# A change to a kernel

A Trainium2 kernel in raw Bass. Each change is traced through the code before it is run; then its result is given, and at the end why.

## The inputs

From the reference program:

~~~python
D_MODEL = 1024
BATCH = 1
SEQ = 256
DEPTH = 1
DEC_BATCH = 8
DEC_SEQ = 4
PAST_LEN = 256
PAGE_SIZE = 128
N_HEADS = 8
HEAD_DIM = D_MODEL // N_HEADS
N_KV_HEADS = 2
GROUP = N_HEADS // N_KV_HEADS
N_IDX_HEADS = 8
IDX_DIM = 64
TOPK_MAX = 256
Q_BLOCK = 128
D_CONV = D_MODEL
CONV_WIDTH = 31
N_SUBKEYS = 128
N_EXPERTS = N_SUBKEYS * N_SUBKEYS
PEER_HEADS = 8
PEER_KEY_DIM = 256
PEER_HALF = PEER_KEY_DIM // 2
PEER_TOPK = 16
PEER_CHUNK = 256
N_ADA = 6
EPS = 1e-6
NEG_INF = -1e30
SPLITS = (N_HEADS * HEAD_DIM, N_KV_HEADS * HEAD_DIM, N_KV_HEADS * HEAD_DIM,
          N_IDX_HEADS * IDX_DIM, IDX_DIM, N_IDX_HEADS, 2 * D_CONV, 2 * D_MODEL)
D_IN = sum(SPLITS)
F32 = jnp.float32
kernel_name = 'dsa_conformer_peer_adaln_decode_step'
~~~

The reference program's inputs, by name, type and shape:

~~~text
x_prompt: float32 [1, 256, 1024]
x_sample: float32 [8, 4, 1024]
cache_k: float32 [20, 128, 2, 128]
cache_v: float32 [20, 128, 2, 128]
cache_idx_k: float32 [20, 128, 64]
state_conv: float32 [8, 30, 1024]
page_table: int32 [8, 2]
c_prompt: float32 [1, 1024]
c_sample: float32 [8, 1024]
w_ada: float32 [1024, 6144]
b_ada: float32 [6144]
g_norm1: float32 [1024]
g_norm2: float32 [1024]
w_in: float32 [1024, 6216]
g_q: float32 [128]
g_k: float32 [128]
w_o_attn: float32 [1024, 1024]
w_dw: float32 [31, 1024]
b_dw: float32 [1024]
ln_g: float32 [1024]
ln_b: float32 [1024]
w_conv_out: float32 [1024, 1024]
w_out: float32 [1024, 1024]
w_q_peer: float32 [1024, 2048]
sub_keys1: float32 [128, 128]
sub_keys2: float32 [128, 128]
u_emb: float32 [16384, 1024]
v_emb: float32 [16384, 1024]
~~~

## The kernel

This version passes the check below. Parts that the changes do not touch are left out, as marked.

~~~python
from contextlib import ExitStack
import numpy as np
import concourse.bass as bass
from concourse import mybir
P = 128
D = 1024
KC = D // P
TP, NSEQ, TD = 256, 8, 4
TS = NSEQ * TD
T = TP + TS
NQ = TP // P
NT = NQ + 1
NG = 1 + NSEQ
H, KV = 8, 2
HG = H // KV
IH, ID = 8, 64
CW = 31
LEFT = CW - 1
PAGE, NPAGES = 128, 2
PAST = PAGE * NPAGES
PROMPT_TOPK = TP // 4
SAMPLE_TOPK = (PAST + TD) // 4
NSUB, PH, PTOP = 128, 8, 16
EPS = 1e-6
NEG = -1e30
TAKEN = -3e38
R = 4
ADA_COLS = 512
NGRP = 6 * D // ADA_COLS
NFIRST = 2 * D // ADA_COLS
CG = ADA_COLS // P
QK_SCALE = P ** -0.5
IDX_SCALE = ID ** -0.5
HEAD_SCALE = IH ** -0.5
VW = KV * P + IH
CONV = [(kind, k) for k in range(KC) for kind in ("conv_a", "conv_g")]
LINEAR = (CONV[:12] + [("ki", 0)] + [("qi", n) for n in range(4)] + CONV[12:]
# ... lines 38 to 42 left out
TILE, NLIN = {}, NFIRST * R
# ... lines 44 to 46 left out
NTILES = NLIN + 2 * NSUB
FIRST = [2, 0, 3, 1]
CW_ADA = 32
def spread(keys, start, each, every=1):
    out, n = [], start
    for i, key in enumerate(keys):
        out.append(key)
        if i % every == every - 1 and n < start + each:
            g, s = NFIRST + n // R, n % R
            if s == 1 and g > NFIRST:
                out.append(("turn", g - 1))
            out.append(("ada", g, s))
            n += 1
    assert n == start + each
    return out
HEAD = LINEAR[:LINEAR.index(("gate_a", 0))]
# ... lines 63 to 65 left out
HEAD = spread(HEAD, 0, 16, 2)
GATE_A = spread([("gate_a", n) for n in range(KC)], 16, 8)
GATE_B = [("gate_b", n) for n in range(KC)]
MERGE = []
for n in range(KC):
    MERGE += [("ada", NGRP - 2 + n // R, n % R), ("conv_out", n)]
    if n == 0:
        MERGE.append(("turn", NGRP - 3))
    if n == 4:
        MERGE.append(("turn", NGRP - 2))
REST = [("turn", NGRP - 1)] + [(kind, n) for kind, m in (("attn_out", KC), ("out", KC), ("peer_q", 2 * PH))
                               for n in range(m)]
PLAN = HEAD + GATE_A + GATE_B + MERGE + REST
def at_of(key):
    return TILE[key[:2]] + key[2] if key[0] == "ada" else TILE[key]
POS = {("ada", g, s): i * R + s for i, g in enumerate(FIRST) for s in range(R)}
LOADS = [g * R + s for g in FIRST for s in range(R)]
for key in PLAN:
    if key[0] not in ("v", "turn"):
        POS[key] = len(LOADS)
        LOADS.append(at_of(key))
assert len(LOADS) == NLIN and sorted(LOADS) == list(range(NLIN))
MIXED = TP // 4
BEFORE = 44
SOFTMAX = 20
TURN = BEFORE - R
AFTER = NSUB - MIXED - BEFORE
assert BEFORE % R == 0 and MIXED % R == 0 and AFTER % R == 0 and NSUB % R == 0
NWIDE = 8
assert NWIDE % R == 0 and NWIDE + R <= NFIRST * R
def loaded(pos):
    return 16 * ((pos - NWIDE) // R + 1)
def slot_of(c):
    return (NLIN + c) % R
def loads_before(c):
    return (NLIN + c - NWIDE) // R
BANKED = [key for key in PLAN if key[0] not in ("conv_a", "ada")]
NBANK = 2
BANK = {key: n % NBANK for n, key in enumerate(BANKED)}
ACT_EVAC, n_evac = {}, 0
for key in BANKED:
    if key[0] in ("ki", "qi", "v", "gate_a", "gate_b", "turn", "peer_q"):
        n_evac += 1
        ACT_EVAC[key] = n_evac
# ... lines 110 to 112 left out
STAGES = [("gate_a", "gate_b"), ("conv_out",), ("attn_out",), ("out",), ("peer_q",)]
CUT = [key for key in PLAN if any(key[0] in kinds for kinds in STAGES)]
QK = [("k", n) for n in range(KV)] + [("q", n) for n in range(H)]
QK_AT = 3
def tokens(t):
    return (slice(t * P, t * P + P), P) if t < NQ else (slice(TP, T), TS)
def build(nc, a):
    f32, f32r, bf16 = mybir.dt.float32, mybir.dt.float32r, mybir.dt.bfloat16
    i32, u32 = mybir.dt.int32, mybir.dt.uint32
    ALU, ACT, AX = mybir.AluOpType, mybir.ActivationFunctionType, mybir.AxisListType
    with ExitStack() as ctx:
        def sb(name, *shape, dt=f32):
            return ctx.enter_context(nc.sbuf_tensor(name, [P] + list(shape), dt))
        def sem(name):
            return ctx.enter_context(nc.semaphore(name))
# ... lines 128 to 131 left out
        NBIG = NSUB * T
        big = sb("big", NBIG)
        with ExitStack() as before_gates:
            def sb_early(name, *shape, dt=f32):
                return before_gates.enter_context(nc.sbuf_tensor(name, [P] + list(shape), dt))
# ... lines 137 to 146 left out
            def __init__(self, tensor, size):
                self.tensor, self.size, self.at = tensor, size, 0
            def take(self, *shape, dt=None):
                n = int(np.prod(shape))
                v = self.tensor[:, self.at:self.at + n]
                self.at += n
                assert self.at <= self.size, (self.at, self.size)
                if dt is not None:
                    v = v.bitcast(dt)
                names = "abcd"[:len(shape)]
                if len(shape) > 1:
                    v = v.rearrange(f"p ({' '.join(names)}) -> p {' '.join(names)}",
                                    **{c: s for c, s in zip(names[1:], shape[1:])})
                return v
# ... lines 161 to 259 left out
        tail.at = NSUB * TP
        rows_a = tail.take(2, D)
        rows = [rows_a[:, 0], rows_a[:, 1], big[:, 18 * TP:18 * TP + D]]
        NROW = len(rows)
        s_pick = rows_a[:, 0, 0:3 * PH * PTOP].rearrange("p (w k) -> p w k", w=3).bitcast(u32)
        s_sum = tail.take(D)
        act_odd = tail.take(R, TP)
        NHOT = 4
        parts = sb("parts", 4, TP)
        act = sb("act", 2, T)
        gate2 = sb("gate2", KC, NG)
        hot1 = sb("hot1", NHOT, 2, P, dt=f32r)
        hot2 = sb("hot2", NHOT, P, dt=f32r)
        act_bs = [parts[:, :, :], act_odd]
        pick_at = sb("pick_at", 3, TS, dt=u32)
        pick_gate = pick_at[:, 2].bitcast(f32)
        pick_act = sb("pick_act", TS)
        fold = sb("fold", TS)
        wr = rhs_parts[:, :, :].rearrange("p a n -> p (a n)")[:, 0:4 * TP].rearrange("p (s a t) -> p s a t", a=2, t=TP)
        end = Region(big, NBIG)
        xe = end.take(KC, T)
        ye = end.take(KC, T)
        assert end.at <= 18 * TP
        dtmp = s_sum[:, 0:KC * TS]
        act_dram = nc.dram_tensor("act_dram", [P, NSUB, TP], f32, kind="Internal").ap()
        s_act_dram = nc.dram_tensor("s_act_dram", [NSUB * P * TS, 1], f32, kind="Internal").ap()
        s_act_rows = s_act_dram.rearrange("(c p t) o -> c p (t o)", p=P, t=TS)
        x_dram = nc.dram_tensor("x_dram", [P, KC, T], f32, kind="Internal").ap()
        ps = [ctx.enter_context(nc.psum_tensor(f"ps{b}", [P, 512], f32)) for b in range(8)]
        lin, adab, stb, pa = ps[0:NBANK], ps[2], ps[3], ps[4:8]
        iota_ps = ps[7][:, 0:P]
        tile_loaded = [sem(f"tile_loaded{s}") for s in range(R)]
        wide_loaded = [sem(f"wide_loaded{n}") for n in range(NWIDE)]
        tile_done = sem("tile_done")
        v_done = sem("v_done")
        u_done = sem("u_done")
        bank_done = sem("bank_done")
        o_done = sem("o_done")
        hi_ready = sem("hi_ready")
        lo_ready = sem("lo_ready")
        hi_used = sem("hi_used")
        act_stored = [sem(f"act_stored{s}") for s in range(2)]
        act_loaded = [sem(f"act_loaded{s}") for s in range(2)]
        s_picked = sem("s_picked")
        s_picks_in = sem("s_picks_in")
        s_weighted = sem("s_weighted")
        row_in = [sem(f"row_in{s}") for s in range(NROW)]
        row_zero = sem("row_zero")
        row_summed = sem("row_summed")
        s_folded = sem("s_folded")
        y_half = sem("y_half")
        s_scaled = sem("s_scaled")
        x_stored = sem("x_stored")
        x_loaded = sem("x_loaded")
        rhs_hi = sem("rhs_hi")
        rhs_lo = sem("rhs_lo")
        s_rhs_hi = sem("s_rhs_hi")
        s_rhs_lo = sem("s_rhs_lo")
        lin_hi = sem("lin_hi")
        lin_hi_used = sem("lin_hi_used")
        lin_lo = sem("lin_lo")
        hot_used = sem("hot_used")
        w_hi = sem("w_hi")
        w_lo = sem("w_lo")
        conv_stored = sem("conv_stored")
        mask_in = sem("mask_in")
        c_in = sem("c_in")
        inputs = sem("inputs")
        state_in = sem("state_in")
        conv_staged = sem("conv_staged")
# ... lines 330 to 409 left out
        gelued = sem("gelued")
        weighted = sem("weighted")
        y_out = sem("y_out")
        stored = sem("stored")
        dve_step = sem("dve_step")
        def seq(v, n=TD):
            return v.rearrange("p (b t) -> p b t", t=n)
        block = ctx.enter_context(nc.Block())
        @block.sync
        def _(sp):
            def load(n, slot):
                sp.dma_start(ring[:, slot, :], a["stream"][n]).then_inc(tile_loaded[slot], 16)
# ... lines 422 to 438 left out
            def load_expert(c, n):
                sp.wait_ge(hi_ready, c + 1)
                sp.wait_ge(lo_ready, c + 1)
                sp.dma_start(ring[:, slot_of(n), :],
                             a["stream"][bass.ds(c + (NLIN + R), 1)].rearrange("o p n -> (o p) n"))\
                    .then_inc(tile_loaded[slot_of(n)], 16)
            def u_turn(g):
                for n in range(R):
                    load_expert(g * R + n, n)
                    sp.wait_ge(gelued, g * R + (n + 1))
                    sp.dma_start(act_dram[:, bass.ds(g * R + n, 1), :].rearrange("p o t -> p (o t)"), act[:, n % 2, 0:TP])\
                        .then_inc(act_stored[n % 2], 16)
                    sp.dma_start(s_act_rows[bass.ds(g * R + n, 1)].rearrange("o p t -> (o p) t"), act[:, n % 2, TP:T])\
                        .then_inc(act_stored[n % 2], 16)
            with sp.Fori(0, NSUB // R - 2) as g:
                u_turn(g)
            sp.wait_ge(gate_copied, 2 * MIXED)
            for s in range(2):
                sp.wait_ge(act_stored[s], 32 * (NSUB // 2 - R))
            for b in range(2):
                sp.dma_start(act_bs[b], act_dram[:, b * R:(b + 1) * R, :]).then_inc(act_loaded[b], 16)
            sp.wait_ge(s_picked, 2)
            for q4 in range(4):
                sp.dma_start(pick_at[q4 * TS:(q4 + 1) * TS], s_pick[0:TS, :, q4 * TS:(q4 + 1) * TS])\
                    .then_inc(s_picks_in, 16)
            with sp.Fori(NSUB // R - 2, NSUB // R) as g:
                u_turn(g)
            for s in range(2):
                sp.wait_ge(act_stored[s], 32 * NSUB // 2)
            def v_turn(g, b):
                sp.wait_ge(w_lo, g * R)
                sp.dma_start(act_bs[b], act_dram[:, bass.ds(g * R + R, R), :]).then_inc(act_loaded[b], 16)
                for n in range(R):
                    load_expert(g * R + (NSUB + n), n)
            for n in range(R):
                load_expert(NSUB + n, n)
            with sp.Fori(0, 5) as g2:
                v_turn(g2 * 2 + 1, 0)
                v_turn(g2 * 2 + 2, 1)
            sp.dma_start(xe, x_dram).then_inc(x_loaded, 16)
            with sp.Fori(5, NSUB // (2 * R) - 1) as g2:
                v_turn(g2 * 2 + 1, 0)
                v_turn(g2 * 2 + 2, 1)
            sp.wait_ge(s_scaled, 2)
            for half in range(2):
                ks = slice(half * KC // 2, (half + 1) * KC // 2)
                sp.wait_ge(y_out, ks.stop)
                sp.dma_start(a["yT"][:, ks], ye[:, ks]).then_inc(stored, 16)
            sp.wait_ge(stored, 16 * 6)
        @block.gpsimd
        def _(pool):
            pool.dma_start(pages[0:1, :], a["pages"]).then_inc(pages_in, 16)
            nc.gpsimd.memset(cs, 0.0).then_inc(zeroed, 1)
            nc.gpsimd.memset(ones[:, :], 1.0).then_inc(zeroed, 1)
            nc.gpsimd.memset(eps, EPS).then_inc(zeroed, 1)
            nc.gpsimd.memset(zp[:, :, 0:LEFT], 0.0).then_inc(zeroed, 1)
            nc.gpsimd.memset(pick_head, 0.0).then_inc(zeroed, 1)
            pool.wait_ge(zeroed, 5)
            nc.gpsimd.memset(pick_head[:, len(QK) - 1:len(QK)], 1.0).then_inc(zeroed, 1)
            pool.wait_ge(mod_turned, 2)
            pool.dma_start(v_w, a["v_w"]).then_inc(vw_in, 16)
            for dst, src in ((dist_w, "dist"), (causal_w, "causal")):
                pool.dma_start(dst, a[src]).then_inc(mask_in, 16)
            pool.wait_ge(rhs_hi, KC)
            nc.gpsimd.tensor_tensor(rhs_parts[:, 1], hT[:, :, :].rearrange("p k t -> p (k t)"),
                                    rhs_parts[:, 0].bitcast(f32), ALU.subtract).then_inc(rhs_lo, KC)
            pool.wait_ge(conv_staged, 2)
            pool.dma_start(a["convpT"], staged_p).then_inc(conv_stored, 16)
            pool.dma_start(a["convsT"], staged_s).then_inc(conv_stored, 16)
            def low_tiles(kinds):
                for n, key in enumerate(CUT):
                    if key[0] in kinds:
                        pool.wait_ge(lin_hi, n + 1)
                        if n >= 2:
                            pool.wait_ge(tile_done, POS[CUT[n - 2]] + 1)
                        nc.gpsimd.tensor_tensor(split[:, n % 2, 1], ring[:, POS[key] % R, :],
                                                split[:, n % 2, 0].bitcast(f32), ALU.subtract).then_inc(lin_lo, 1)
            low_tiles(("gate_a",))
            pool.wait_ge(y_prompt, KC)
            pool.wait_ge(y_sample, 1)
            pool.wait_ge(conv_stored, 32)
            nc.gpsimd.memset(s_q, 0.0).then_inc(s_q_zero, 1)
            for dst, src in ((alibi_past, "alibi_past"), (alibi_new[0:TS], "alibi_new"), (own[0:TS], "own")):
                pool.dma_start(dst, a[src]).then_inc(attn_in, 16)
# ... lines 523 to 536 left out
            def cut_low(c, n, used, value=None):
                pool.wait_ge(hi_ready, c + 1)
                if value is not None:
                    pool.wait_ge(used, value)
                nc.gpsimd.tensor_tensor(split[:, n % 2, 1], ring[:, slot_of(n), :], split[:, n % 2, 0].bitcast(f32),
                                        ALU.subtract).then_inc(lo_ready, 1)
            for n in range(R):
                cut_low(n, n, u_done, n - 1 if n >= 2 else None)
            with pool.Fori(1, NSUB // R) as g:
                for n in range(R):
                    cut_low(g * R + n, n, u_done, g * R + (n - 1))
            value_rows = a["stream"].rearrange("c p n -> (c p) n")
            def gather_row(j):
                pool.indirect_dma_start(rows[j % NROW], None, value_rows,
                                        bass.IndirectOffsetOnAxis(ap=pick_at[:, 0, j:j + 1], axis=0))\
                    .then_inc(row_in[j % NROW], 16)
            def gather_score(j):
                pool.indirect_dma_start(pick_act[:, j:j + 1], None, s_act_dram,
                                        bass.IndirectOffsetOnAxis(ap=pick_at[:, 1, j:j + 1], axis=0))\
                    .then_inc(row_in[j % NROW], 16)
            pool.wait_ge(gate_copied, 2 * MIXED)
            nc.gpsimd.memset(s_sum, 0.0).then_inc(row_zero, 1)
            pool.wait_ge(s_picks_in, 64)
            for j in range(2):
                gather_row(j)
            for s in range(2):
                pool.wait_ge(act_stored[s], 32 * NSUB // 2)
            for j in range(TS):
                if j == 2:
                    pool.wait_ge(weighted, 18 + D // TP)
                if j >= NROW:
                    pool.wait_ge(row_summed, j - NROW + 1)
                if j >= 2:
                    gather_row(j)
                gather_score(j)
        @block.scalar
        def _(eng):
            def square_all(src, *ready):
                eng.wait_ge(*ready)
                nc.scalar.activation(xn[:, :, :], src[:, :, :], ACT.Square).then_inc(squares, 1)
            def root(value):
                eng.wait_ge(stats, value)
                nc.scalar.activation(rstd, stb[:, 0:T], ACT.Sqrt, bias=eps, scale=1.0 / D).then_inc(stat_r, 1)
            eng.dma_start(cT, a["cT"]).then_inc(c_in, 16)
            eng.dma_start(x[:, :, :], a["xT"]).then_inc(inputs, 16)
            for dst, src in ((ident[:, :], "ident"), (iota_f, "iota"), (gnorm[:, :, :], "gnorm"), (badaT, "badaT")):
                eng.dma_start(dst, a[src]).then_inc(consts, 16)
            eng.wait_ge(c_in, 16)
            eng.wait_ge(zeroed, 1)
            nc.scalar.activation(cs[:, :, 0:NG], cT, ACT.Sigmoid).then_inc(c_sig, 1)
            square_all(x, inputs, 16)
            eng.wait_ge(zeroed, 6)
            root(1)
            for dst, src in ((staged_s, "stateT"), (wdw, "wdw"), (cvec, "cvec"), (qkg, "qkg")):
                eng.dma_start(dst, a[src]).then_inc(conv_in, 16)
            for i in range(NFIRST):
                eng.wait_ge(tile_done, (i + 1) * R)
                nc.scalar.activation(m_row[:, i], lin[i % 2][:, 0:P], ACT.Copy).then_inc(ada_copied, 1)
            def group_copy(g):
                eng.wait_ge(tile_done, POS["ada", g, R - 1] + 1)
                if g >= NFIRST + 2:
                    eng.wait_ge(group_turned, g - NFIRST - 1)
                nc.scalar.activation(m_row2[:, g % 2], adab[:, 0:P], ACT.Copy).then_inc(ada_copied, 1)
            def turned_copy(g):
                key = ("turn", g)
                eng.wait_ge(group_turned, g - NFIRST + 1)
                nc.scalar.activation(mod[:, g // 2, g % 2 * CG:(g % 2 + 1) * CG],
                                     lin[BANK[key]][:, 0:P].rearrange("p (c g) -> p c g", g=CW_ADA)[:, :, 0:NG],
                                     ACT.Copy).then_inc(act_evac, 1)
            def evac(key, dst, func=ACT.Copy):
                eng.wait_ge(tile_done, POS[key] + 1)
                nc.scalar.activation(dst, lin[BANK[key]][:, 0:T], func).then_inc(act_evac, 1)
            def cut_tile(key):
                n, at = CUT.index(key), POS[key]
                eng.wait_ge(tile_loaded[at % R], loaded(at))
                if n >= 2:
                    eng.wait_ge(lin_hi_used, n - 1)
                    eng.wait_ge(lin_lo, n - 1)
                nc.scalar.activation(split[:, n % 2, 0], ring[:, at % R, :], ACT.Copy).then_inc(lin_hi, 1)
            def cut_rhs(src, ready, each):
                for k in range(KC):
                    if k == 0 or each:
                        eng.wait_ge(ready, max(1, each * (k + 1)))
                    nc.scalar.activation(rhs_parts[:, 0, k * T:(k + 1) * T], src[:, k], ACT.Copy).then_inc(rhs_hi, 1)
            cut_rhs(hT, h_ready, 3)
            eng.wait_ge(conv_in, 64)
            nc.scalar.activation(zs[:, :, :, 0:LEFT], staged_s, ACT.Copy).then_inc(state_in, 1)
            def load_page(n):
                page = eng.value_load(pages[0:1, n:n + 1], min_val=0, max_val=a["cache_k"].shape[0] - 1)
                for dst, src in ((cache_i[0:ID, n], "cache_i"), (cache_i[ID:P, n], "cache_i"),
                                 (cache_k[:, n].rearrange("p v n -> p (v n)"), "cache_k"), (cache_v[:, n], "cache_v")):
                    eng.dma_start(dst, a[src][bass.ds(page, 1)].rearrange("o p n -> (o p) n")).then_inc(cache_in, 16)
            for key in HEAD:
# ... lines 630 to 652 left out
                else:
# ... lines 654 to 658 left out
                    if key == ("q", 3):
                        eng.wait_ge(z_ready, 2 * KC)
                        nc.scalar.activation(staged_s, zs[:, :, :, TD:TD + LEFT], ACT.Copy).then_inc(conv_staged, 1)
                        nc.scalar.activation(staged_p, zp[:, :, TP:TP + LEFT], ACT.Copy).then_inc(conv_staged, 1)
            cut_tile(("gate_a", 1))
            eng.wait_ge(conv_stored, 32)
# ... lines 665 to 691 left out
            for par in range(2):
                cols = slice(par * 128, par * 128 + 128)
                nc.scalar.activation(s_relu[:, :, cols], pa[par][:, 0:256].rearrange("p (m b) -> p m b", m=NPAGES),
                                     ACT.Relu, scale=IDX_SCALE).then_inc(s_relued, 1)
                nc.scalar.activation(n_relu[0:TS, cols], pa[par][0:TS, 256:384], ACT.Relu, scale=IDX_SCALE)\
                    .then_inc(s_relued, 1)
# ... lines 698 to 706 left out
            for n in range(NQ * H + 2):
# ... lines 708 to 720 left out
                if 1 <= n <= NQ * H:
# ... lines 722 to 724 left out
                    if m >= 2:
                        eng.wait_ge(mixed, m - 1)
                    nc.scalar.activation(prT[:, m % 2, 0:keys], pa[2][:, 0:keys], ACT.Copy).then_inc(turned_copied, 1)
                if n >= 2:
                    m = n - 2
# ... lines 730 to 766 left out
            eng.wait_ge(h2_ready, 1)
            nc.scalar.activation(hi_all[:, :, TP:T], h2[:, :, TP:T], ACT.Copy).then_inc(s_rhs_hi, 1)
            for k in range(KC):
                eng.wait_ge(h2_ready, k + 2)
# ... lines 771 to 773 left out
            for n in range(2 * PH):
# ... lines 775 to 777 left out
                if n % 4 == 3:
                    for t in range(NT):
# ... lines 780 to 782 left out
                        nc.scalar.activation(sc[0:rows, t, n - 3:n + 1],
                                             pa[m % 4][0:rows, :].rearrange("p (a b) -> p a b", b=NSUB), ACT.Copy)\
                            .then_inc(pscore_copied, 1)
            def cut_high(c, n, loaded, first=False):
                eng.wait_ge(tile_loaded[slot_of(n)], loaded)
                if not first:
                    eng.wait_ge(hi_used, c - 1)
                    eng.wait_ge(lo_ready, c - 1)
                nc.scalar.activation(split[:, n % 2, 0], ring[:, slot_of(n), :], ACT.Copy).then_inc(hi_ready, 1)
            def gelu(c, n, first=False):
                eng.wait_ge(u_done, c + 1)
                if not first:
                    eng.wait_ge(act_stored[n % 2], 32 * (c // 2))
                nc.scalar.activation(act[:, n % 2], ps[n % 2][:, 0:T], ACT.Gelu_apprx_tanh).then_inc(gelued, 1)
            def first_of(n):
                return 16 * (loads_before(n) + 1)
# ... lines 799 to 801 left out
            for c in range(R):
                cut_high(c + 1, (c + 1) % R, first_of((c + 1) % R) + 16 * ((c + 1) // R), c == 0)
                gelu(c, c, c < 2)
            def turn(g, tokens4):
                for n in range(R):
                    m = (n + 1) % R
                    cut_high(g * R + (n + 1), m, g * 16 + (first_of(m) + 16 * ((n + 1) // R)))
                    eng.wait_ge(u_done, g * R + (n + 1))
                    eng.wait_ge(act_stored[n % 2], g * 64 + 32 * (n // 2))
                    nc.scalar.activation(act[:, n % 2], ps[n % 2][:, 0:T], ACT.Gelu_apprx_tanh).then_inc(gelued, 1)
                    if tokens4:
                        for pair in range(2):
                            eng.wait_ge(hot_used, g * (2 * R) + (2 * (n - BEFORE) + pair + 1))
                            both = ps[2 + 2 * (n % 2) + pair][:, :].rearrange("p (t a i) -> p a i t", t=2, a=2)
                            nc.scalar.activation(gate_mat[:, :, bass.ds(g * (4 * R) + (4 * (n - BEFORE) + 2 * pair), 2)],
                                                 both[:, 0], ACT.Copy).then_inc(gate_high, 1)
            with eng.Fori(1, SOFTMAX // R) as g:
                turn(g, False)
            for t in range(NT):
                rows = tokens(t)[1]
                eng.wait_ge(top_max, t + 1)
                nc.scalar.activation(tv[0:rows, t], tv[0:rows, t], ACT.Exp).then_inc(top_exp, 1)
            with eng.Fori(SOFTMAX // R, TURN // R) as g:
                turn(g, False)
            for n in range(3):
                eng.wait_ge(picks_turned, n + 1)
                nc.scalar.activation(parts[:, n].bitcast(f32r) if n == 2 else parts[:, n], pa[n][:, 0:TP], ACT.Copy)\
                    .then_inc(picks_copied, 1)
            turn(TURN // R, False)
            with eng.Fori(BEFORE // R, (BEFORE + MIXED) // R) as g:
                turn(g, True)
            with eng.Fori((BEFORE + MIXED) // R, NSUB // R) as g:
                turn(g, False)
            def v_turn(g, b, first=False, last=False):
                for n in range(R):
                    eng.wait_ge(weighted, g * R + (n + 1))
                    if not first or n >= 2:
                        eng.wait_ge(o_done, g * R + (n - 1))
                    nc.scalar.activation(wr[:, n % 2, 0], act_bs[b][:, n], ACT.Copy).then_inc(w_hi, 1)
                    m = (n + 1) % R
                    if not (last and n == R - 1):
                        cut_high(g * R + (NSUB + n + 1), m, g * 16 + (first_of(m) + 16 * (NSUB // R + (n + 1) // R)))
            eng.wait_ge(u_done, NSUB)
            v_turn(0, 0, first=True)
            v_turn(1, 1)
            with eng.Fori(1, NSUB // (2 * R) - 1) as g2:
                v_turn(g2 * 2, 0)
                v_turn(g2 * 2 + 1, 1)
            v_turn(NSUB // R - 2, 0)
            v_turn(NSUB // R - 1, 1, last=True)
        @block.vector
        def _(dve):
            V = nc.vector
            steps = [0]
            def step(ins):
                steps[0] += 1
                ins.then_inc(dve_step, 1)
            def settle(back=0):
                dve.wait_ge(dve_step, steps[0] - back)
            def root(n):
                dve.wait_ge(stat_r, n)
                step(V.reciprocal(rstd, rstd))
                settle()
            def over_chunks(v):
                return v.unsqueeze(1).to_broadcast([P, KC, T])
            def wide(v):
                return v.unsqueeze(2).to_broadcast([P, NSEQ, TD])
            dve.wait_ge(c_sig, 1)
            V.tensor_tensor(cs[:, :, 0:NG], cs[:, :, 0:NG], cT, ALU.mult).then_inc(c_silu, 1)
# ... lines 871 to 876 left out
            for half in range(2):
                ks = slice(half * CG, (half + 1) * CG)
                dve.wait_ge(mod_turned, half + 1)
                scale, shift = (pa[half][:, i * P:(i + 1) * P].rearrange("p (c g) -> p c g", g=CW_ADA)[:, :, 0:NG]
                                for i in range(2))
                for which, turned_cols in ((1, scale), (0, shift)):
                    bias = badaT[:, which * KC + half * CG:which * KC + (half + 1) * CG]
                    step(V.tensor_tensor(mod[:, which, ks], turned_cols, bias.unsqueeze(2).to_broadcast([P, CG, NG]),
                                         ALU.add))
                settle(1)
# ... lines 887 to 1029 left out
            def merge_conv(n):
                key = ("conv_out", n)
                dve.wait_ge(tile_done, POS[key] + 1)
                dve.wait_ge(act_evac, ACT_EVAC["gate_b", n])
                V.tensor_tensor(gb[:, n], lin[BANK[key]][:, 0:T], gb[:, n], ALU.mult).then_inc(gated, 1)
            def bias(n):
                t, h = divmod(n, H)
                keys = P * (t + 1)
                slope = 2.0 ** (-8.0 * (h + 1) / H)
                step(V.scalar_tensor_tensor(bias_h[:, n % 2, 0:keys], dist[t], -slope, selb[:, t, 0:keys],
                                            ALU.mult, ALU.add))
# ... lines 1041 to 1097 left out
            def low_rhs(src, stage):
                for k in range(KC):
                    part = slice(k * T, (k + 1) * T)
                    dve.wait_ge(rhs_hi, stage * KC + k + 1)
                    V.tensor_tensor(rhs_parts[:, 1, part], src[:, k], rhs_parts[:, 0, part].bitcast(f32), ALU.subtract)\
                        .then_inc(rhs_lo, 1)
# ... lines 1104 to 1112 left out
            low_rhs(ga, 3)
            dve.wait_ge(act_evac, ACT_EVAC["turn", NGRP - 1])
            later = mod[:, 2:6].rearrange("p a k g -> p (a k) g")
            step(V.tensor_tensor(later, later, badaT[:, 2 * KC:6 * KC].unsqueeze(2).to_broadcast([P, 4 * KC, NG]), ALU.add))
# ... lines 1117 to 1121 left out
            def residual(k, src, gain, xin, dst, tmp, done):
                V.scalar_tensor_tensor(dst[:, k, 0:TP], src[0], gain[:, k, 0:1], xin[:, k, 0:TP],
                                       ALU.mult, ALU.add).then_inc(done, 1)
                V.tensor_tensor(seq(tmp), seq(src[1]), gain[:, k, 1:NG].unsqueeze(2).to_broadcast([P, NSEQ, TD]),
                                ALU.mult).then_inc(done, 1)
                dve.wait_ge(done, 3 * k + 2)
                V.tensor_tensor(dst[:, k, TP:T], tmp, xin[:, k, TP:T], ALU.add).then_inc(done, 1)
                dve.wait_ge(done, 3 * k + 3)
# ... lines 1130 to 1135 left out
            def per_seq(v):
                return v.unsqueeze(3).to_broadcast([P, KC, NSEQ, TD])
# ... lines 1138 to 1163 left out
                def each(fn):
                    for t, n in units:
                        rows = tokens(t)[1]
                        settle(nu - 1)
                        step(fn(rows, t, n))
# ... lines 1169 to 1259 left out
            def one_hot(token, slot):
                col = bass.ds(token, 1)
                V.tensor_scalar(hot2[:, slot], iota_ps, parts[:, 1, col], None, ALU.is_equal)
                return V.scalar_tensor_tensor(hot1[:, slot], iota_ps.unsqueeze(1).to_broadcast([P, 2, P]),
                                              parts[:, 0, col], parts[:, 2:4, col].to_broadcast([P, 2, P]),
                                              ALU.is_equal, ALU.mult)
            def gate_sum(g, pair, odd):
                both = ps[2 + 2 * odd + pair][:, :].rearrange("p (t a i) -> p a i t", t=2, a=2)
                gates = gate_mat[:, :, bass.ds(g * 4 + 2 * pair, 2)]
                dve.wait_ge(gate_high, g * 2 + (pair + 1))
                V.tensor_tensor(gates, both[:, 1], gates, ALU.add).then_inc(gate_copied, 1)
            def token_pairs(g, odd, first=False):
                for pair in range(2):
                    if not first:
                        dve.wait_ge(hot_used, g * 2 + (pair - 1))
                    for j in range(2):
                        last = one_hot(g * 4 + (2 * pair + j), 2 * pair + j)
                    last.then_inc(hot_ready, 1)
                    if not first:
                        gate_sum(g - 1, pair, 1 - odd)
# ... lines 1280 to 1284 left out
            for pair in range(2):
                dve.wait_ge(hot_used, 2 * (MIXED - 1) + pair + 1)
                gate_sum(MIXED - 1, pair, 1)
            dve.wait_ge(gate_copied, 2 * MIXED)
            def weights(g2, b, n):
                dve.wait_ge(act_loaded[b], g2 * 16 + 16)
                V.tensor_tensor(act_bs[b][:, n], act_bs[b][:, n],
                                gate_mat[:, bass.ds(g2 * (2 * R) + (b * R + n), 1)].rearrange("p o t -> p (o t)"),
                                ALU.mult).then_inc(weighted, 1)
            def low(c, b, n):
                dve.wait_ge(w_hi, c + 1)
                V.tensor_tensor(wr[:, n % 2, 1], act_bs[b][:, n], wr[:, n % 2, 0].bitcast(f32), ALU.subtract)\
                    .then_inc(w_lo, 1)
            def value_low(c, n, used, value):
                dve.wait_ge(hi_ready, c + (NSUB + 1))
                dve.wait_ge(used, value)
                V.tensor_tensor(split[:, n % 2, 1], ring[:, slot_of(n), :], split[:, n % 2, 0].bitcast(f32),
                                ALU.subtract).then_inc(lo_ready, 1)
            def scale_pick(j, turn, slot):
                col = bass.ds(j, 1)
                dve.wait_ge(row_in[slot], turn * 32 + 32)
                V.tensor_tensor(pick_act[:, col], pick_act[:, col], pick_gate[:, col], ALU.mult).then_inc(s_weighted, 1)
            def add_row(j, slot):
                dve.wait_ge(s_weighted, j + 1)
                if not isinstance(j, int) or j:
                    dve.wait_ge(row_summed, j)
                V.scalar_tensor_tensor(s_sum, rows[slot], pick_act[:, bass.ds(j, 1)], s_sum, ALU.mult, ALU.add)\
                    .then_inc(row_summed, 1)
            ADDS = (1, 4, 6)
            def v_turns(g2, first=False, last=False, sparse=None, adds=ADDS):
                for i in range(2 * R):
                    b, n = divmod(i, R)
                    c = g2 * (2 * R) + i
                    if first and i == 0:
                        weights(g2, 0, 0)
                    low(c, b, n)
                    slot = adds.index(i) if sparse is not None and i in adds else None
                    if slot is not None:
                        scale_pick(sparse * NROW + slot, sparse, slot)
                    if i + 1 < 2 * R:
                        weights(g2, (i + 1) // R, (i + 1) % R)
                    elif not last:
                        weights(g2 + 1, 0, 0)
                    value_low(c, n, *((u_done, NSUB - 1 + i) if first and i < 2 else (o_done, c - 1)))
                    if slot is not None:
                        add_row(sparse * NROW + slot, slot)
            SPARSE, TURNS = 3, TS // NROW
            v_turns(0, first=True)
            with dve.Fori(1, SPARSE) as g2:
                v_turns(g2)
            dve.wait_ge(row_zero, 1)
            v_turns(SPARSE, sparse=0)
            with dve.Fori(SPARSE + 1, SPARSE + TURNS) as g2:
                v_turns(g2, sparse=g2 - SPARSE)
            v_turns(SPARSE + TURNS, sparse=TURNS, adds=ADDS[:TS % NROW])
            with dve.Fori(SPARSE + TURNS + 1, NSUB // (2 * R) - 1) as g2:
                v_turns(g2)
            v_turns(NSUB // (2 * R) - 1, last=True)
            dve.wait_ge(x_loaded, 16)
            def first_half(k):
                dve.wait_ge(bank_done, k + 1)
                V.scalar_tensor_tensor(ye[:, k, 0:TP], ps[k][:, 0:TP], gate2[:, k, 0:1], xe[:, k, 0:TP], ALU.mult, ALU.add)\
                    .then_inc(y_half, 1)
            def second_half(k):
                dve.wait_ge(y_half, k + 1)
                V.scalar_tensor_tensor(ye[:, k, 0:TP], ps[k][:, TP:2 * TP], gate2[:, k, 0:1], ye[:, k, 0:TP], ALU.mult,
                                       ALU.add).then_inc(y_out, 1)
            first_half(0)
            for k in range(KC):
                if k + 1 < KC:
                    first_half(k + 1)
                second_half(k)
                if k == 4:
                    dve.wait_ge(s_folded, 1)
                    V.tensor_tensor(dtmp.rearrange("p (k b t) -> p k b t", b=NSEQ, t=TD),
                                    ps[0][:, 0:KC * TS].rearrange("p (k b t) -> p k b t", b=NSEQ, t=TD),
                                    gate2[:, :, 1:NG].unsqueeze(3).to_broadcast([P, KC, NSEQ, TD]), ALU.mult)\
                        .then_inc(s_scaled, 1)
                    dve.wait_ge(s_scaled, 1)
                    V.tensor_tensor(ye[:, :, TP:T], dtmp.rearrange("p (k c) -> p k c", c=TS), xe[:, :, TP:T], ALU.add)\
                        .then_inc(s_scaled, 1)
        @block.tensor
        def _(pe):
            MM = nc.tensor.matmul
            def sums(src, out, n):
                for k in range(n):
                    last = MM(out[:, 0:T], ones[:, :], src[:, k], start=(k == 0), stop=(k == n - 1))
                return last
            def linear(key, rhs, chunk_ready=None):
                if key[0] == "conv_a":
                    bank = pa[key[1] % 4]
                    if key[1] >= 4:
                        pe.wait_ge(z_ready, 2 * (key[1] - 4) + 2)
                else:
                    bank = lin[BANK[key]]
                    free(BANKED.index(key))
# ... lines 1381 to 1402 left out
            def linear_cut(key, *halves):
# ... lines 1404 to 1408 left out
                for half in halves or range(2):
# ... lines 1410 to 1420 left out
                    for k in range(half * KC // 2, (half + 1) * KC // 2):
                        if first:
                            pe.wait_ge(rhs_lo, stage * KC + k + 1)
                        last = MM(out, hi[:, k], h_lo[:, k], start=False, stop=False)
                last.then_inc(lin_hi_used, 1) if 1 in (halves or range(2)) else None
                if halves == (0,):
                    return
# ... lines 1428 to 1446 left out
            def later_ada(key):
                kind, g, s = key
                if s == 0 and g > NFIRST:
                    pe.wait_ge(ada_copied, g)
                ada_tile(g, s, adab)
            def turn_group(g):
                key = ("turn", g)
                free(BANKED.index(key))
                pe.wait_ge(ada_copied, g + 1)
                nc.tensor.transpose(lin[BANK[key]][:, 0:P], m_row2[:, g % 2], ident[:, :]).then_inc(group_turned, 1)
# ... lines 1457 to 1473 left out
            def qk_sum(n):
                pe.wait_ge(act_evac, ACT_EVAC[QK[n]])
                if n == 0:
                    pe.wait_ge(stat_r, 1)
                last = MM(stb[0:len(QK), 0:T], pick_head[:, len(QK) - 1 - n:2 * len(QK) - 1 - n], sq_qk[n],
                          start=(n == 0), stop=(n == len(QK) - 1))
                if n == len(QK) - 1:
                    last.then_inc(qk_sums, 1)
# ... lines 1482 to 1682 left out
            pe.wait_ge(pscore_copied, 4 * NT)
            def scores(c, n, first=False, gates=None):
                pe.wait_ge(hi_ready, c + 1)
                if not first:
                    pe.wait_ge(gelued, c - 1)
                u_hi, u_lo = (split[:, n % 2, part].rearrange("p (k m) -> p k m", m=P) for part in range(2))
                out = ps[n % 2][:, 0:T]
# ... lines 1690 to 1693 left out
                if gates:
                    gates(0)
                pe.wait_ge(lo_ready, c + 1)
                for k in range(KC):
                    last = MM(out, u_lo[:, k], h_hi[:, k], start=False, stop=(k == KC - 1))
                last.then_inc(u_done, 1)
                if gates:
                    gates(1)
# ... lines 1702 to 1712 left out
            for n in range(R):
                scores(TURN + n, n)
            def gate_tokens(q, n, pair, first=False):
                if not first:
                    pe.wait_ge(gate_copied, q * 2 + (pair - 3))
                pe.wait_ge(hot_ready, q * 2 + (pair + 1))
                for j in range(2):
                    s = 2 * pair + j
                    last = MM(ps[2 + 2 * (n % 2) + pair][:, j * 2 * P:(j + 1) * 2 * P], hot2[:, s],
                              hot1[:, s].rearrange("p a i -> p (a i)"), start=True, stop=True)
                last.then_inc(hot_used, 1)
            for n in range(R):
                scores(BEFORE + n, n, gates=lambda pair: gate_tokens(n, n, pair, n < 2))
            with pe.Fori(1, MIXED // R) as g:
                for n in range(R):
                    scores(g * R + (BEFORE + n), n, gates=lambda pair: gate_tokens(g * R + n, n, pair))
            with pe.Fori((BEFORE + MIXED) // R, NSUB // R) as g:
                for n in range(R):
                    scores(g * R + n, n)
            def outputs(c, n, first=False, last=False):
                v = [split[:, n % 2, part].rearrange("p (k m) -> p k m", m=P) for part in range(2)]
                w_both = wr[:, n % 2].rearrange("p a t -> p (a t)")
                def high(k):
                    return MM(ps[k][:, 0:2 * TP], v[0][:, k], w_both, start=first, stop=last)
                def lower(k):
                    return MM(ps[k][:, 0:TP], v[1][:, k], wr[:, n % 2, 0], start=False, stop=False)
                pe.wait_ge(hi_ready, c + (NSUB + 1))
                pe.wait_ge(w_lo, c + 1)
                if last:
                    pe.wait_ge(lo_ready, c + (NSUB + 1))
                    for k in range(KC):
                        lower(k)
                        high(k).then_inc(bank_done, 1)
                        if k == 4:
                            samples()
                    return
                for k in range(KC):
                    ins = high(k)
                ins.then_inc(hi_used, 1)
                pe.wait_ge(lo_ready, c + (NSUB + 1))
                for k in range(KC):
                    ins = lower(k)
                ins.then_inc(o_done, 1)
            def samples():
                pe.wait_ge(row_summed, TS)
                pe.wait_ge(y_out, 1)
                for k in range(KC):
                    ins = MM(ps[0][:, k * TS:(k + 1) * TS], s_sum[:, k * P:(k + 1) * P], fold[:, :], start=True, stop=True)
                ins.then_inc(s_folded, 1)
            pe.wait_ge(gelued, NSUB)
            pe.wait_ge(gate_copied, 2 * MIXED)
            for n in range(R):
                outputs(n, n, first=n == 0)
            with pe.Fori(1, NSUB // R - 1) as g:
                for n in range(R):
                    outputs(g * R + n, n)
            for n in range(R):
                outputs(NSUB - R + n, n, last=n == R - 1)
def constants():
    p, s = np.arange(P), np.arange(TP)
    pos = (np.arange(NQ)[None, :] * P + p[:, None])[:, :, None]
    dist = (pos - s).astype(np.float32)[:, NQ - 1]
    slope = 2.0 ** (-8.0 * np.arange(1, H + 1) / H)
    t4 = np.arange(TD)
    key = np.arange(NPAGES)[None, :] * P + p[:, None]
    past = -slope[:, None] * (PAST + t4 - key[:, :, None, None])
    past = np.broadcast_to(past[:, :, None], (P, NPAGES, NSEQ, H, TD))
    ts = np.arange(TS)
# ... lines 1781 to 1792 left out
    def chunks(m):
        return m.reshape(-1, m.shape[-1] // P, P).transpose(2, 1, 0)
    def cut(w):
        return w.reshape(KC, P, -1, P).transpose(2, 1, 0, 3).reshape(-1, P, D)
# ... lines 1797 to 1831 left out
OUTS = {"yT": (P, KC, T), "kT": (P, KV, T), "v_prompt": (P, NQ, KV * P), "v_sample": (TS, KV * P), "kiT": (ID, T),
        "convpT": (P, KC, LEFT), "convsT": (P, KC, NSEQ, LEFT)}
def kernel(**inputs):
# ... lines 1835 to 1839 left out
    for name, m in arrays.items():
        aps[name] = nc.dram_tensor(f"in_{name}", m.shape, mybir.dt.from_np(m.dtype), kind="ExternalInput").ap()
    for name, shape in OUTS.items():
        aps[name] = nc.dram_tensor(f"out_{name}", shape, mybir.dt.float32, kind="ExternalOutput").ap()
# ... lines 1844 to 1855 left out
~~~

## The check

Each version is built for the chip and then run in the instruction-level simulator with its race detector on. The run must end, and the outputs must be finite and agree with the reference within bounds. A version can fail by a data race, a semaphore race, a deadlock, NaN or inf, wrong values, a read of memory that it has not written, or a refusal by the build. The simulator fills memory that was never written with NaN and refuses most reads of bytes that still belong to an earlier tile. The race detector takes semaphore waits and drains, with what follows from them, as order. Queue order serves between TensorE's matmuls and transposes, except in the row-tile case below; on another engine it does not order a compute instruction's write after an earlier compute instruction's read, whatever the distance. It also counts as data races, when nothing orders them, two engines on one PSUM bank and 32-partition quadrant, reads included; two matmuls from different row tiles of one tiling mode into one bank and quadrant; and two Pool instructions in which different Q7 cores both read or both write the same 16 partitions, the cores being counted from each operand's start partition. A wait on an engine's compute instruction covers its earlier compute instructions. Most reads of SBUF or PSUM bytes last written under another tensor's name are refused, padding included.

## Change 1, to the kernel above

~~~diff
--- before.py
+++ after.py
@@ -87,7 +87,7 @@
 assert len(LOADS) == NLIN and sorted(LOADS) == list(range(NLIN))
 MIXED = TP // 4
 BEFORE = 44
-SOFTMAX = 20
+SOFTMAX = 28
 TURN = BEFORE - R
 AFTER = NSUB - MIXED - BEFORE
 assert BEFORE % R == 0 and MIXED % R == 0 and AFTER % R == 0 and NSUB % R == 0
@@ -275,10 +275,11 @@
         pick_gate = pick_at[:, 2].bitcast(f32)
         pick_act = sb("pick_act", TS)
         fold = sb("fold", TS)
-        wr = rhs_parts[:, :, :].rearrange("p a n -> p (a n)")[:, 0:4 * TP].rearrange("p (s a t) -> p s a t", a=2, t=TP)
+        wr = hot1[:, :, :, :].rearrange("p n a i -> p (n a i)").rearrange("p (s a t) -> p s a t", a=2, t=TP)
         end = Region(big, NBIG)
         xe = end.take(KC, T)
         ye = end.take(KC, T)
+        y_low = act[:, :, 0:TP]
         assert end.at <= 18 * TP
         dtmp = s_sum[:, 0:KC * TS]
         act_dram = nc.dram_tensor("act_dram", [P, NSUB, TP], f32, kind="Internal").ap()
@@ -308,6 +309,8 @@
         row_summed = sem("row_summed")
         s_folded = sem("s_folded")
         y_half = sem("y_half")
+        y_scaled_low = sem("y_scaled_low")
+        y_odd = sem("y_odd")
         s_scaled = sem("s_scaled")
         x_stored = sem("x_stored")
         x_loaded = sem("x_loaded")
@@ -482,7 +485,8 @@
             sp.wait_ge(s_scaled, 2)
             for half in range(2):
                 ks = slice(half * KC // 2, (half + 1) * KC // 2)
-                sp.wait_ge(y_out, ks.stop)
+                sp.wait_ge(y_out, ks.stop // 2)
+                sp.wait_ge(y_odd, ks.stop // 2)
                 sp.dma_start(a["yT"][:, ks], ye[:, ks]).then_inc(stored, 16)
             sp.wait_ge(stored, 16 * 6)
         @block.gpsimd
@@ -569,6 +573,11 @@
                 if j >= 2:
                     gather_row(j)
                 gather_score(j)
+            for n in range(KC // 2):
+                k = 2 * n + 1
+                pool.wait_ge(y_half, k + 1)
+                pool.wait_ge(y_scaled_low, n + 1)
+                nc.gpsimd.tensor_tensor(ye[:, k, 0:TP], ye[:, k, 0:TP], y_low[:, n % 2], ALU.add).then_inc(y_odd, 1)
         @block.scalar
         def _(eng):
             def square_all(src, *ready):
@@ -830,18 +839,22 @@
             turn(TURN // R, False)
             with eng.Fori(BEFORE // R, (BEFORE + MIXED) // R) as g:
                 turn(g, True)
-            with eng.Fori((BEFORE + MIXED) // R, NSUB // R) as g:
+            with eng.Fori((BEFORE + MIXED) // R, NSUB // R - 1) as g:
                 turn(g, False)
+            def weight_high(c, b, n):
+                eng.wait_ge(weighted, c + 1)
+                nc.scalar.activation(wr[:, n % 2, 0], act_bs[b][:, n], ACT.Copy).then_inc(w_hi, 1)
+            for n in range(2):
+                weight_high(n, 0, n)
+            turn(NSUB // R - 1, False)
             def v_turn(g, b, first=False, last=False):
                 for n in range(R):
-                    eng.wait_ge(weighted, g * R + (n + 1))
                     if not first or n >= 2:
                         eng.wait_ge(o_done, g * R + (n - 1))
-                    nc.scalar.activation(wr[:, n % 2, 0], act_bs[b][:, n], ACT.Copy).then_inc(w_hi, 1)
+                        weight_high(g * R + n, b, n)
                     m = (n + 1) % R
                     if not (last and n == R - 1):
                         cut_high(g * R + (NSUB + n + 1), m, g * 16 + (first_of(m) + 16 * (NSUB // R + (n + 1) // R)))
-            eng.wait_ge(u_done, NSUB)
             v_turn(0, 0, first=True)
             v_turn(1, 1)
             with eng.Fori(1, NSUB // (2 * R) - 1) as g2:
@@ -849,6 +862,15 @@
                 v_turn(g2 * 2 + 1, 1)
             v_turn(NSUB // R - 2, 0)
             v_turn(NSUB // R - 1, 1, last=True)
+            for s in range(2):
+                eng.wait_ge(act_stored[s], 32 * NSUB // 2)
+            for n in range(KC // 2):
+                k = 2 * n + 1
+                eng.wait_ge(bank_done, k + 1)
+                if n >= 2:
+                    eng.wait_ge(y_odd, n - 1)
+                nc.scalar.activation(y_low[:, n % 2], ps[k][:, TP:2 * TP], ACT.Copy, scale=gate2[:, k, 0:1])\
+                    .then_inc(y_scaled_low, 1)
         @block.vector
         def _(dve):
             V = nc.vector
@@ -1325,6 +1347,8 @@
                         weights(g2, (i + 1) // R, (i + 1) % R)
                     elif not last:
                         weights(g2 + 1, 0, 0)
+                    if first and i == 0:
+                        dve.wait_ge(lo_ready, NSUB)
                     value_low(c, n, *((u_done, NSUB - 1 + i) if first and i < 2 else (o_done, c - 1)))
                     if slot is not None:
                         add_row(sparse * NROW + slot, slot)
@@ -1353,7 +1377,8 @@
             for k in range(KC):
                 if k + 1 < KC:
                     first_half(k + 1)
-                second_half(k)
+                if k % 2 == 0:
+                    second_half(k)
                 if k == 4:
                     dve.wait_ge(s_folded, 1)
                     V.tensor_tensor(dtmp.rearrange("p (k b t) -> p k b t", b=NSEQ, t=TD),
@@ -1746,7 +1771,9 @@
                         if k == 4:
                             samples()
                     return
-                for k in range(KC):
+                for k in (0, *range(2, KC), 1) if first else range(KC):
+                    if first and k == 1:
+                        pe.wait_ge(gelued, NSUB)
                     ins = high(k)
                 ins.then_inc(hi_used, 1)
                 pe.wait_ge(lo_ready, c + (NSUB + 1))
@@ -1759,7 +1786,7 @@
                 for k in range(KC):
                     ins = MM(ps[0][:, k * TS:(k + 1) * TS], s_sum[:, k * P:(k + 1) * P], fold[:, :], start=True, stop=True)
                 ins.then_inc(s_folded, 1)
-            pe.wait_ge(gelued, NSUB)
+            pe.wait_ge(gelued, NSUB - 1)
             pe.wait_ge(gate_copied, 2 * MIXED)
             for n in range(R):
                 outputs(n, n, first=n == 0)
~~~

### Trace

1. The diff, in order.
- `SOFTMAX` 20 to 28: ACT loop bounds around the `top_exp` activations.
- `wr` moves from `rhs_parts` to `hot1`; `y_low = act[:, :, 0:TP]` is a new view.
- New semaphores `y_scaled_low` and `y_odd`.
- SP's final waits become `y_out` and `y_odd`, each at `ks.stop // 2`.
- Pool gains four adds into `ye[:, k, 0:TP]` for odd k.
- ACT: turn 31 leaves its loop, `weight_high` for 0 and 1 goes ahead of it, and `eng.wait_ge(u_done, NSUB)` goes.
- ACT tail: four scaled copies from `ps[k][:, TP:2 * TP]`, odd k.
- DVE: an added wait `lo_ready >= NSUB` in the first value turn; `second_half` for even k only.
- PE: the first `outputs` visits banks 0, 2..7, 1, with `gelued` waits of 127 and then 128.

2. `SOFTMAX`. The ACT loops become turns 1..6 and 7..9, then the picks, then turn 10 (`TURN // R` = 10). The bounds stay contiguous, and the three exponentials still precede the `picks_turned` waits. DVE's and PE's lines around the picks are left out; nothing printed opposes the shift.

3. `wr` in `hot1`: does the size fit? 4 x 2 x 128 = 1024 elements, and 2 x 2 x 256 = 1024. The dtype is `f32r`, so `bitcast(f32)` in `low` and the f32r matmul operand remain legal. Could an old one-hot still be read? DVE waits `hot_used` 127 and 128, then `gate_copied` 128, before `weights(0, 0, 0)`. ACT writes `wr` after `weighted >= 1`, so all one-hot writes and PE reads come before it. Both halves are rewritten before PE reads, under the name `hot1`. That closes.

4. The early `weight_high`: can ACT stall ahead of turn 31? ACT has then issued gelus 0..123. SP's loop runs to g = 29, which needs `gelued` 120. It waits `act_stored` of 32 * 60 = 1920, then loads `act_bs[0]`. `gate_copied` 128 needs only scores up to 107. So `act_loaded[0]` reaches 16 without turn 31. DVE gives `weighted` 1; ACT gives `w_hi` 1; DVE's `low` runs, then `weights(0, 0, 1)` gives `weighted` 2, before DVE reaches the new `lo_ready` wait. ACT proceeds into turn 31. No cycle appears.

5. `lo_ready` is raised by Pool to 128 and by DVE after that. Formerly DVE's first `low` sat behind `u_done` 128 through `w_hi`. Now `w_hi` 1 comes early, so could DVE's increment stand in for Pool's 128th? `dve.wait_ge(lo_ready, NSUB)` precedes `value_low(0)`, so DVE's increment is always the 129th. `value_low(0)` also waits `u_done` 127, which covers scores 126, the last reader of `split[:, 0, 1]`; `value_low(1)` waits 128. Closed.

6. The removed `u_done` 128 wait on ACT. Turn 31 with n = 3 waits `u_done` at 31 * 4 + 4 = 128 itself. In `v_turn(0, first=True)`, n = 0 and 1 do only `cut_high(129)` and `cut_high(130)`; n = 2 waits `o_done` 1 and then does `weight_high(2)`. Later turns test `o_done` before `weighted`, in place of the reverse, with the same pair of conditions. For c = 50, `o_done` 49 needs outputs 48, which needs nothing from weight 50.

7. PE's first `outputs`. `gelued` 127 covers gelu 126, the last reader of `ps[0]`. Gelu 127 reads `ps[1]`, and PE waits `gelued` 128 before `high(1)`. Banks 2..5 are covered by `gate_copied` 128, and DVE's reads of `iota_ps` in bank 7 precede that. `hi_used` hangs on the last matmul, k = 1; the Trainium skill's TensorE page states that matmuls complete in program order, so that increment covers the other seven. ACT's `cut_high(128)` gives `hi_ready` 129 before gelu 127, which itself needs only `u_done` 128, so no stall.

8. Output counts. `second_half` runs for k = 0, 2, 4, 6, so `y_out` ends at 4; Pool brings `y_odd` to 4. SP waits 2 and 2 for chunks 0..3, then 4 and 4. `samples()` waits `y_out` 1, still k = 0, so `ps[0]` is free. DVE's k = 4 sample branch writes columns `TP:T` only, disjoint from Pool's adds.

9. Pool's add, n = 0: k = 1 waits `y_half` 2 (`first_half(1)` has written `ye[:, 1]`) and `y_scaled_low` 1. All operands are f32 in SBUF, starting at partition 0, which is legal for Pool. `y_low` slot reuse: ACT at n = 2 waits `y_odd` 1, and at n = 3 waits 2. The `act` buffers are free after `act_stored` 2048 on both slots. The SBUF side holds.

10. ACT's tail on PSUM. For n = 0 its waits are `act_stored` 2048 and `bank_done` 2; then it reads `ps[1][:, 256:512]`. DVE's `first_half(1)` waits `bank_done` 2 and reads `ps[1][:, 0:256]`. Does any edge order these reads? ACT has no wait on `y_half`, `y_out` or another late DVE count; `if n >= 2: eng.wait_ge(y_odd, n - 1)` is skipped. DVE's `first_half` has no wait on `y_scaled_low`. Its earlier `w_hi` waits precede ACT's tail, and ACT's last `weighted` wait precedes DVE's tail. Both engines are released by the same PE increment.

11. Different columns do not help. One bank holds 512 fp32, so both halves of `ps[1]` lie in one 2 KiB bank, and both reads cover all four quadrants. The skill's PSUM page reports that ScalarE reading with VectorE reading in one bank and quadrant raises the collision even on disjoint columns. The check counts reads too.

12. The other odd banks: k = 3 (n = 1) is equally open. For k = 5, `y_odd` 1 only proves `y_half` 2, not 6; for k = 7, `y_odd` 2 proves `y_half` 4, not 8. Four unordered pairs exist. In the old code only DVE read these banks, with `second_half` behind `first_half` on the same engine.

13. Weighing. The early weights, the shared `lo_ready` and the bank order close on printed lines. The unordered ACT and DVE reads of `ps[1]` are a missing edge on every schedule, first met at k = 1. Values would probably come out right in the simulator, so the race report is what stops the run. The forecast is a data race by PSUM bank conflict.

Verdict before the run: it fails with a data race (chance of passing: 4 in 100).

### Result

The version failed with a data race.

~~~text
PsumBankConflict: PSUM bank conflict (core 0): Activation READ(ps1) and the earlier DVE READ(ps1) both use PSUM bank 1, partitions 0-31, and nothing orders them: the earlier instruction is DVE instruction #2133 and engine Activation is only synchronized with DVE instructions through #2131.
Prior Instruction I-6000 : DVE TensorScalarPtr wait:S[bank_done]>=2 out=[dt.float32@big_set+2592:[[36864, 128], [1, 256]]] in=[dt.float32@ps1_set:[[512, 128], [1, 256]], dt.float32@gate2_set+9:[[72, 128], [1, 1]], dt.float32@big_set+288:[[36864, 128], [1, 256]]] op0=AluOpType.mult reverse0=False op1=AluOpType.add reverse1=False apply_transpose=False is_tensor_scalar_addr=False is_scalar_tensor_tensor=True is_tensor_tensor_scan=False negate_second_output=False  update:S[y_half]++1
Current Instruction I-2977 : ACT Activation wait:S[bank_done]>=2 out=[dt.float32@act_set:[[576, 128], [1, 256]]] in=[dt.float32@ps1_set+256:[[512, 128], [1, 256]], 0, dt.float32@gate2_set+9:[[72, 128], [1, 1]], 0] func=ActivationFunctionType.Copy  update:S[y_scaled_low]++1
~~~

## Trying a fix

Steps 10 to 12 found this: Activation I-2977 and DVE I-6000 (#2133, `first_half(1)`) both read bank 1 after `bank_done` 2, and Activation's order reaches only #2131. The repair makes each scaled copy wait for `y_half` k + 1, covering all four odd banks.

~~~diff
--- before.py
+++ after.py
@@ -868,4 +868,5 @@
                 k = 2 * n + 1
                 eng.wait_ge(bank_done, k + 1)
+                eng.wait_ge(y_half, k + 1)
                 if n >= 2:
                     eng.wait_ge(y_odd, n - 1)
~~~

`first_half(k)` raises `y_half` to k + 1, so its read ends before Activation's copy; even k stays with DVE alone. No `first_half` waits on Activation or Pool, and `samples()` needs only `y_out` 1, so no cycle forms. Pool's adds already wait for both writers, and SP's counts reach 4 and 4. The remaining risk is a fault in the later tail that the stopped run never reached. Chance of passing: 91 in 100.

The patched version passed the check.

The run confirms that the wait on `y_half` k + 1 cures the fault: ACT's copy follows DVE's read of the same bank. The try's "`samples()` needs only `y_out` 1" left out its wait on `row_summed` >= `TS`; DVE's value turns raise that count before `first_half(0)`, so there is still no cycle. All four waits were run together, in the simulator and not on a chip. The patch gives up the overlap of those two reads, and the wait on `bank_done` above it is now implied. A wait on `y_scaled_low` in `first_half` for odd k would order the pair the other way.

## Why change 1 failed

The deciding rule is the check's own, which counts two engines on one PSUM bank and quadrant, reads included. Before the change `second_half` read the odd banks on DVE itself, so no second engine read them there.

A run on a chip would be harmed whenever the reads overlap: the Trainium skill's PSUM page reports `PSUM_COLLISION` for such reads, and mostly wrong data.

The trace in hindsight. The forecast was right, and steps 10 to 12 decided it and hold. The run reported the pair at k = 1; the later pairs rest on step 12's counts. Step 7's "needs only `u_done` 128" is not right: gelu 127 also waits `act_stored[1]` >= 31 * 64 + 32 = 2016. SP's stores through chunk 125 meet that without gelu 127, so its "no stall" stands. Step 8's "columns `TP:T` only" is right for `ye` alone: the branch also writes `dtmp`, which lies in `s_sum` and which Pool's adds do not touch. Step 2 rested partly on left-out DVE and PE lines and said so. The patched version keeps the early weights, the `lo_ready` wait and the bank order, so the doubts of steps 4, 5 and 7 are settled as far as the check goes.

To carry over. When two engines access one PSUM bank and quadrant, reads included, as when part of an evacuation moves to a second engine, check that waits or drains put one access before the other, in either order; a shared producer semaphore and disjoint columns do not.
